# A change to a kernel

A Trainium2 kernel in raw Bass. Each change is traced through the code before it is run; then its result is given, and at the end why.

## The inputs

From the reference program:

~~~python
D_MODEL = 1024
BATCH = 1
SEQ = 256
DEPTH = 2
ATTN_HEADS = 8
ATTN_HEAD_DIM = 64
ATTN_V_DIM = 2 * ATTN_HEAD_DIM
ATTN_WIDTH = ATTN_HEADS * ATTN_V_DIM
Q_BLOCK = 128
NUM_BUCKETS = 32
MAX_DISTANCE = 128
SSM_INNER = 2 * D_MODEL
SSM_HEAD_DIM = 64
SSM_HEADS = SSM_INNER // SSM_HEAD_DIM
SSM_GROUPS = 4
SSM_STATE = 128
SSM_CONV = 5
SSM_CHUNK = 128
SSM_CONV_CH = SSM_INNER + 2 * SSM_GROUPS * SSM_STATE
MOE_GROUPS = 4
MOE_EXPERTS_PER_GROUP = 8
MOE_EXPERTS = MOE_GROUPS * MOE_EXPERTS_PER_GROUP
MOE_TOPK = 2
MOE_FF = 512
MOE_BLOCK = 128
Q_COLS = ATTN_HEADS * 2 * ATTN_HEAD_DIM
K_COLS = ATTN_HEADS * 2 * ATTN_HEAD_DIM
V_COLS = ATTN_WIDTH
Z_COLS = SSM_INNER
XBC_COLS = SSM_CONV_CH
DT_COLS = 2 * SSM_HEADS
GATE_COLS = D_MODEL
SPLITS = list(np.cumsum([Q_COLS, K_COLS, V_COLS, Z_COLS, XBC_COLS, DT_COLS, GATE_COLS]))
IN_COLS = Q_COLS + K_COLS + V_COLS + Z_COLS + XBC_COLS + DT_COLS + 2 * GATE_COLS
RMS_EPS = 1e-6
_drawn_inputs = setup_inputs
def setup_inputs(seed: int = 0) -> dict:
    key = jax.random.key(seed)
    ks = jax.random.split(key, 26)
    f32 = jnp.float32
    L = DEPTH
    def nrm(k, shape, scale):
        return jax.random.normal(k, shape, f32) * scale
    dt0 = jnp.exp(jax.random.uniform(ks[9], (L, 2, SSM_HEADS), f32, math.log(1e-3), math.log(1e-1)))
    return {
        "x": nrm(ks[0], (BATCH, SEQ, D_MODEL), 1.0),
        "norm1_g": 1.0 + nrm(ks[1], (L, D_MODEL), 0.02),
        "w_in": nrm(ks[2], (L, D_MODEL, IN_COLS), D_MODEL ** -0.5),
        "qk_norm_g": 1.0 + nrm(ks[3], (L, 2, ATTN_HEAD_DIM), 0.02),
        "lambda_qk": nrm(ks[4], (L, 4, ATTN_HEAD_DIM), 0.1),
        "attn_head_norm_g": 1.0 + nrm(ks[5], (L, ATTN_V_DIM), 0.02),
        "rel_bias": nrm(ks[6], (NUM_BUCKETS, ATTN_HEADS), 0.5),
        "conv_w": nrm(ks[7], (L, SSM_CONV, SSM_CONV_CH), SSM_CONV ** -0.5),
        "conv_b": nrm(ks[8], (L, SSM_CONV_CH), 0.02),
        "dt_bias": dt0 + jnp.log(-jnp.expm1(-dt0)),
        "a_log": jnp.log(jax.random.uniform(ks[10], (L, 2, SSM_HEADS), f32, 1.0, 16.0)),
        "d_skip": 1.0 + nrm(ks[11], (L, SSM_HEADS), 0.1),
        "ssm_norm_g": 1.0 + nrm(ks[12], (L, SSM_INNER), 0.02),
        "w_attn_out": nrm(ks[13], (L, ATTN_WIDTH, D_MODEL), ATTN_WIDTH ** -0.5),
        "w_ssm_out": nrm(ks[14], (L, SSM_INNER, D_MODEL), SSM_INNER ** -0.5),
        "w_out": nrm(ks[15], (L, D_MODEL, D_MODEL), D_MODEL ** -0.5),
        "norm2_g": 1.0 + nrm(ks[16], (L, D_MODEL), 0.02),
        "w_router_group": nrm(ks[17], (L, D_MODEL, MOE_GROUPS), D_MODEL ** -0.5),
        "b_router_group": nrm(ks[18], (L, MOE_GROUPS), 0.01),
        "w_router_expert": nrm(ks[19], (L, D_MODEL, MOE_EXPERTS), D_MODEL ** -0.5),
        "b_router_expert": nrm(ks[20], (L, MOE_EXPERTS), 0.01),
        "w_exp_gate": nrm(ks[21], (L, MOE_EXPERTS, D_MODEL, MOE_FF), D_MODEL ** -0.5),
        "w_exp_up": nrm(ks[22], (L, MOE_EXPERTS, D_MODEL, MOE_FF), D_MODEL ** -0.5),
        "w_exp_down": nrm(ks[23], (L, MOE_EXPERTS, MOE_FF, D_MODEL), MOE_FF ** -0.5),
    }
def setup_inputs(seed=0):
    import zlib
    import numpy as np
    out = dict(_drawn_inputs(seed))
    spreads = {}
    factors = {'b_router_group': 3.927}
    for name, (base, spread) in spreads.items():
        noise = np.random.default_rng([zlib.crc32(name.encode()), seed]).standard_normal(out[name].shape)
        drawn = base * np.exp(spread * noise) if base else spread * noise
        out[name] = jnp.asarray(drawn.astype(out[name].dtype))
    for name, factor in factors.items():
        out[name] = (out[name] * factor).astype(out[name].dtype)
    return out
~~~

## The kernel

This version passes the check below. Parts that the changes do not touch are left out, as marked.

~~~python
from contextlib import ExitStack
import numpy as np
import concourse.bass as bass
from concourse import mybir
F32 = mybir.dt.float32
F32R = mybir.dt.float32r
BF16 = mybir.dt.bfloat16
I32 = mybir.dt.int32
ALU = mybir.AluOpType
ACT = mybir.ActivationFunctionType
AX = mybir.AxisListType.X
P = 128
D = 1024
DEPTH = 2
TT = 2
KD = D // P
# ... lines 17 to 20 left out
INNER = 2 * D
# ... lines 22 to 40 left out
FB = XB + 6
CHUNKS = 8
HIGHS = 4
# ... lines 44 to 54 left out
REST = (FB + 3) * CHUNKS
# ... lines 56 to 180 left out
class Phase:
    def __init__(self, layer, unit=None, group=None):
        self.layer, self.unit, self.group = layer, unit, group
        self.made = {}
    def plan(self, key):
        return (MIX_PLAN if self.unit is None else UNIT_PLAN)[key]
class Signal:
    def __init__(self, sem, mixer, unit, step=1, credit=0):
        self.sem, self.mixer, self.unit, self.step, self.credit = sem, mixer, unit, step, credit
    def at(self, ph, k):
        v = k * self.step + self.credit
        if ph.unit is not None:
            return self.sem, v + ph.unit * (self.unit * self.step)
        return self.sem, v + ph.layer * (self.mixer * self.step)
    def up(self, ph):
        ph.made[self] = ph.made.get(self, 0) + 1
        return self.sem, self.step
    def made(self, ph):
        return self.at(ph, ph.made[self])
def encoder(nc, x, columns, shared, w_router, w_dt, w_mix, rel_bias, w_exp_gate, w_exp_up, w_exp_down, out):
# ... lines 201 to 204 left out
    with ExitStack() as ctx:
# ... lines 206 to 241 left out
        high = view(slot_at[3] + 2048, HIGHS, COLS, dt=F32R)
        Z = view(slot_at[4], TT, INNER)
# ... lines 244 to 257 left out
        S = view(r_q, TT, PER_GROUP * CAP, dt=F32R)
# ... lines 259 to 276 left out
        junk = view(r_v, 2 * D)
# ... lines 278 to 304 left out
        lamc = sb("lamc", [P, 2, DEPTH])
# ... lines 306 to 309 left out
        vcols = [sb(f"vcol{i}", [P, R1 + R2]) for i in range(DEPTH)]
# ... lines 311 to 318 left out
        small = sb("small", [P, 48])
# ... lines 320 to 345 left out
        def in_layers(name, *how, **more):
            return [sig(f"{name}_{i}", *how, **more) for i in range(DEPTH)]
# ... lines 348 to 364 left out
        sumsq = sig("sumsq", 3 * 2 + 8 + 1 + 2, 0)
        rs_in = sig("rs_in", 8, 0)
# ... lines 367 to 372 left out
        shifted = [once(f"shifted_{i}") for i in range(DEPTH)]
# ... lines 374 to 389 left out
        z_done = sig("z_done", 8, 0)
# ... lines 391 to 414 left out
        def fill(ph, *key):
            bank, n = ph.plan(key)
            sem_ = fills(ph)[bank].up(ph)
            assert ph.made[fills(ph)[bank]] == n, key
# ... lines 419 to 451 left out
        def highs(chunk):
            h = high[:, chunk % HIGHS, :]
            return h.rearrange("p (k c) -> p k c", k=4) if XB <= chunk // CHUNKS < FB else h
        def chunk_free(ph, chunk):
            use = CHUNK_USE[chunk - HIGHS]
# ... lines 457 to 459 left out
        def check_made(ph, signals):
            for name, s in signals.items():
                want = s.mixer if ph.unit is None else s.unit
                assert ph.made.get(s, 0) == want, (name, ph.made.get(s, 0), want)
        block = ctx.enter_context(nc.Block())
        @block.sync
        def _(sp):
# ... lines 467 to 479 left out
                    sp.dma_start(dst, src).then_inc(*small_in.up(ph))
                sp.dma_start(dtw[:, :, :].rearrange("p k c -> p (k c)"), lr(w_dt).rearrange("a p c -> p (a c)")
                             ).then_inc(*dtw_in.up(ph))
            def layer(l, last):
                ph = Phase(l)
                def lr(a):
                    return a[ds(l, 1)]
                blocks = [w_mix[ds(l * BLOCKS + b, 1)].rearrange("a p f -> p (a f)") for b in range(BLOCKS)]
                def load(j, kind, e):
                    n, slot = expert_block(j, kind, e)
                    src = (w_exp_gate, w_exp_up, w_exp_down)[kind][ds(l * EXPERTS + 2 * j + e, 1)]
                    to = (slot4 if kind == 2 else slot8)[slot]
                    sp.dma_start(to.rearrange("p k f -> p (k f)"), src.rearrange("a p f -> p (a f)")
                                 ).then_inc(*loaded[slot].up(ph))
                def load_part(n, part, parts, signal=None):
                    slot, width = ORDER[n % SLOTS], SLOT // parts
                    cols = slice(part * width, (part + 1) * width)
                    src = (w_exp_gate, w_exp_up, w_exp_down)[n % 6 // 2][ds(l * EXPERTS + 2 * (n // 6) + n % 2, 1)]
                    to = (slot4 if n % 6 // 2 == 2 else slot8)[slot]
                    sp.dma_start(to.rearrange("p k f -> p (k f)")[:, cols], src.rearrange("a p f -> p (a f)")[:, cols]
                                 ).then_inc(*(signal or loaded[slot]).up(ph))
                def used(n):
                    j, kind = n // 6, n % 6 // 2
                    return full(ph, *(("g", j), ("u", j), ("y2", j, 1))[kind])
                for i, src in enumerate(blocks):
                    if i < RING:
                        sp.wait_ge(*filled[0 if i else 1].at(ph, 0))
                    else:
                        sp.wait_ge(*full(ph, *BLOCK_USE[i - RING]))
                    sp.dma_start(slot8[i % RING].rearrange("p k c -> p (k c)"), src).then_inc(*loaded[i % RING].up(ph))
                    if l == 0 and i == RING - 1:
                        vectors(0, ph)
                    if i == RING + 1:
                        sp.wait_ge(*filled[4].at(ph, 0))
                        sp.wait_ge(s_skew, 16)
                        sp.dma_start(BT, bass.AP(table_dram.tensor, 0, [[1, P], [WIN, HEADS], [1, 384]])
# ... lines 516 to 521 stand in the diff
                        load(0, 0, 1)
                        load(0, 2, 0)
                sp.wait_ge(*full(ph, "wa", 1, 1))
                load(0, 1, 0)
                sp.wait_ge(*full(ph, "wo", 0, 1))
                load(0, 1, 1)
                sp.wait_ge(*full(ph, "wo", 1, 1))
                load(0, 2, 1)
                load(1, 0, 0)
                load(1, 0, 1)
                sp.wait_ge(*full(ph, "lgT"))
                load(1, 1, 0)
                for part in range(4):
                    sp.wait_ge(*(quarter_used.at(ph, part + 1) if part < 3 else full(ph, "g", 0)))
                    for n in (SLOTS, SLOTS + 1):
                        load_part(n, part, 4)
                for part in range(2):
                    sp.wait_ge(*(full(ph, "u", 0) if part else quarter_used.at(ph, 4)))
                    for n in (SLOTS + 2, SLOTS + 3):
                        load_part(n, part, 2)
                for n in range(SLOTS + 4, 6 * ALL_PAIRS - 4):
                    sp.wait_ge(*used(n - SLOTS))
                    load(n // 6, n % 6 // 2, n % 2)
                    if n == 2 * SLOTS:
                        sp.wait_ge(*flag_ready.at(ph, 1))
                        sp.sem_inc(s_anchor, 1)
                        over = sp.value_load(flag[0:1, 0:1], min_val=0, max_val=1)
                        if not last:
                            channel_vectors(l + 1, Phase(l + 1))
                            vectors(l + 1, Phase(l + 1))
                for kind in (1, 2):
                    first = 6 * (ALL_PAIRS - 1) + 2 * kind
                    for n in (first, first + 1):
                        sp.wait_ge(*used(n - SLOTS))
                    for part in range(QUARTERS):
                        for n in (first, first + 1):
# ... lines 558 to 570 left out
            def up(ph, j, s):
                sp.dma_start(slot8[s].rearrange("p k f -> p (k f)"), w_exp_up[expert(ph, j, s)].rearrange("a p f -> p (a f)")
                             ).then_inc(*over_loaded[ph.layer][s].up(ph))
# ... lines 574 to 590 left out
            for l in range(DEPTH):
                layer(l, l == DEPTH - 1)
            rows = out.rearrange("b (t p) d -> p (b t) d", p=P)
            for t in range(TT):
                for n in range(2):
                    cols = slice(n * COLS, (n + 1) * COLS)
                    sp.wait_ge(*out_of(Phase(DEPTH - 1), "s", ALL_PAIRS - 1, t, n))
# ... lines 598 to 600 left out
        def _(pe):
            for b in range(8):
                pe.sem_inc(filled[b].sem, 1)
                for i in range(DEPTH):
# ... lines 605 to 608 left out
            pe.matmul(PS[0:HEADS, 7, :], rel[:, :], oh.rearrange("p a b -> p (a b)"),
                      start=True, stop=True).then_inc(s_tab, 1)
            def keep_busy(count):
                for _ in range(count):
                    pe.matmul(PS[:, 3, :], identb[:, :], maskb[:, 0:1, :].to_broadcast([P, 4, P]),
                              start=True, stop=True, skip_group_check=True)
            def transpose2(ph, src, key):
                pe.wait_ge(*free(ph, *key))
                for t in range(TT):
                    ins = pe.transpose(bank(ph, *key)[:, t * P:(t + 1) * P], src(t), ident[:, :])
                ins.then_inc(*fill(ph, *key))
            def part_product(ph, keys, chunk, k, last, xh, xl):
                if k == 0:
                    for key in keys:
                        pe.wait_ge(*free(ph, *key))
                pe.wait_ge(*low_ready.at(ph, chunk + 1))
                for t, key in enumerate(keys):
                    ts = slice(t * P, (t + 1) * P)
                    o = bank(ph, *key)
                    pe.matmul(o, xh[:, k, ts], highs(chunk), start=(k == 0), stop=False)
                    pe.matmul(o, xh[:, k, ts], weights(low8, chunk), start=False, stop=False)
                    ins = pe.matmul(o, xl[:, k, ts], highs(chunk), start=False, stop=(k == last))
                    if k == last:
                        ins.then_inc(*fill(ph, *key))
                if k < last:
                    ins.then_inc(*chunk_used.up(ph))
            def product(ph, keys, first, blocks, xh, xl, ahead=None, behind=None):
                last = blocks * CHUNKS - 1
                for k in range(blocks * CHUNKS):
                    if ahead:
                        ahead(k)
                    part_product(ph, keys, first * CHUNKS + k, k, last, xh, xl)
                    if behind:
                        behind(k)
            def layer(l):
                ph = Phase(l)
# ... lines 645 to 650 stand in the diff
                def first_block(k):
                    if k < KD // 2:
                        row_turn(k + KD // 2)
                for k in range(KD // 2):
                    row_turn(k)
                def qk_transpose(b):
                    for t in range(TT):
                        pe.wait_ge(*out_of(ph, "p", b, t))
                        pe.wait_ge(*free(ph, "qkT", b, t))
                        for h in range(4):
                            ins = pe.transpose(bank(ph, "qkT", b, t)[:, h * P:(h + 1) * P],
                                               qkn[:, t, h * P:(h + 1) * P], ident[:, :])
                        ins.then_inc(*fill(ph, "qkT", b, t))
                for b in range(PB):
# ... lines 665 to 671 stand in the diff
                        pe.wait_ge(*free(ph, "dtT"))
                        o = bank(ph, "dtT")[0:2 * SSM_HEADS, 0:TT * P]
                        for k in range(KD):
                            pe.matmul(o, dtwh[:, k, :], hTh[:, k, :], start=(k == 0), stop=False)
# ... lines 676 to 681 stand in the diff
                        for t in range(TT):
                            ins = pe.matmul(PS[:, 4, t * 64:(t + 1) * 64], dts[:, t * P:(t + 1) * P], ident[0:64, 0:64],
                                            start=True, stop=True)
                        ins.then_inc(*fill(ph, "dt"))
                    if b == 5:
                        pe.wait_ge(*a_ready.at(ph, 1))
                        pe.wait_ge(*free(ph, "ac"))
                        for t in range(TT):
                            for d in range(2):
                                pe.matmul(PS[:, 5, t * P + d * 32:t * P + (d + 1) * 32], tri[:, d, :],
                                          av[:, t, d * 32:(d + 1) * 32], start=True, stop=True)
                            ins = pe.matmul(PS[:, 5, t * P + 64:t * P + 128], ones[:, :], av[:, t, :],
                                            start=True, stop=True)
                        ins.then_inc(*fill(ph, "ac"))
                    if b == 7:
                        pe.wait_ge(*parts_ready.at(ph, 1))
                        pe.wait_ge(*free(ph, "cum"))
                        for c in range(TT):
                            for d in range(2):
                                n = (2 * c + d) * P
                                ins = pe.matmul(PS[0:3 * SSM_HEADS, 6, n:n + P],
                                                parts[:, c, d].rearrange("p s h -> p (s h)"), identb[:, :],
                                                start=True, stop=True)
                        ins.then_inc(*fill(ph, "cum"))
                for c in range(CT + 3):
                    if c < CT:
                        pe.wait_ge(*free(ph, "x", c))
                        o = bank(ph, "x", c)[:, 0:TT * P]
                        for half in range(2):
                            chunk = XB * CHUNKS + 2 * c + half
                            pe.wait_ge(*low_ready.at(ph, chunk + 1))
                            wh, wl = highs(chunk), weights(low8, chunk)
                            for i in range(4):
                                k = 4 * half + i
                                pe.matmul(o, wh[:, i, :], hTh[:, k, :], start=(k == 0), stop=False)
# ... lines 717 to 762 left out
                def next_gate(k):
                    part_product(ph, [("ga", 1, t) for t in range(TT)], REST + k, k, CHUNKS - 1, hTh, hTl)
# ... lines 765 to 830 left out
                pe.wait_ge(*z_done.at(ph, UNITS_SCAN))
                def scan_transposes(c):
                    for k in (2 * c, 2 * c + 1):
                        transpose2(ph, lambda t: Z[:, t, k * P:(k + 1) * P], ("mT", k))
# ... lines 835 to 858 left out
                    for t in range(TT):
                        pe.wait_ge(*out_of(ph, "wo", k // 4, t))
                    transpose2(ph, lambda t: X[:, t, k * P:(k + 1) * P], ("h2", k))
                def logits(k):
                    if k == 0:
                        pe.wait_ge(*free(ph, "lgT"))
                    pe.wait_ge(*out_of(ph, "h2", k))
                    return pe.matmul(bank(ph, "lgT")[0:36, 0:TT * P], wr[:, k, :], hT[:, k, :],
                                     start=(k == 0), stop=(k == KD - 1))
                def first_rows(k):
                    if 1 <= k <= 4:
                        row_transposes(k - 1)
                    elif k in (5, 6):
                        for i in (2 * (k - 5), 2 * (k - 5) + 1):
                            logits(i)
                product(ph, both("wo", 1), FB + 12, 1, mgTh, mgTl, behind=first_rows)
                for k in range(KD // 2, KD):
                    row_transposes(k)
                for k in range(KD // 2, KD):
                    ins = logits(k)
                ins.then_inc(*fill(ph, "lgT"))
                pe.wait_ge(*out_of(ph, "lgT"))
                pe.wait_ge(*free(ph, "lg"))
                for t in range(TT):
                    ins = pe.matmul(PS[:, 0, t * 36:(t + 1) * 36], lgs[:, t * P:(t + 1) * P], ident[0:36, 0:36],
                                    start=True, stop=True)
                ins.then_inc(*fill(ph, "lg"))
                keep_busy(20)
                pe.wait_ge(*mask_ready.at(ph, 1))
                pe.wait_ge(*free(ph, "rank"))
                msk = maskh
                pe.matmul(PS[:, 1, 0:32], tris[:, :], msk[:, 0, :], start=True, stop=True)
                pe.matmul(PS[:, 1, 32:64], tris[:, :], msk[:, 1, :], start=True, stop=False)
                pe.matmul(PS[:, 1, 32:64], onesb[:, :], msk[:, 0, :], start=False, stop=True)
                pe.matmul(PS[:, 1, 64:96], onesb[:, :], msk[:, 0, :], start=True, stop=False)
                pe.matmul(PS[:, 1, 64:96], onesb[:, :], msk[:, 1, :], start=False, stop=True
# ... lines 895 to 902 stand in the diff
                    with pe.Fori(1, PASSES) as b:
                        with pe.Fori(0, GROUPS) as g:
                            unit(Phase(l, (b - 1) * GROUPS + g, g))
                    all_passed(pe, over_drained[l], Phase(l, UNITS - 1))
            def scatter(ph, j, t):
                for n in range(2):
                    pe.wait_ge(*out_of(ph, "y2", j, n))
                    pe.wait_ge(*out_of(ph, "G", j))
                    pe.wait_ge(*free(ph, "s", j, t, n))
                    o, pick_t = bank(ph, "s", j, t, n), Gm[:, t * P:(t + 1) * P]
                    pe.matmul(o, pick_t, yeh[:, n, :], start=True, stop=False)
                    pe.matmul(o, pick_t, yel[:, n, :], start=False, stop=True
                              ).then_inc(*fill(ph, "s", j, t, n))
            def first_pass(ph):
                def gather(h, i):
                    key = ("xg", h, i)
                    if i == 0:
                        pe.wait_ge(*S_ready.at(ph, h + 1))
                    pe.wait_ge(*free(ph, *key))
                    for k in (2 * i, 2 * i + 1):
                        for t in range(TT):
                            for part in (XNh, XNl):
                                ins = pe.matmul(bank(ph, *key)[:, (k % 2) * HALF:(k % 2 + 1) * HALF],
                                                part[:, t, k * P:(k + 1) * P], S2[h % 2][:, t, :],
                                                start=(t == 0 and part is XNh), stop=(t == TT - 1 and part is XNl))
                    ins.then_inc(*fill(ph, *key))
                def first_gather(i, t, part):
                    for k in (2 * i, 2 * i + 1):
                        ins = pe.matmul(bank(ph, "xg", 0, i)[:, (k % 2) * HALF:(k % 2 + 1) * HALF],
                                        part[:, t, k * P:(k + 1) * P], S2[0][:, t, :],
                                        start=(part is XNh and t == 0 and k % 2 == 0),
                                        stop=(part is XNl and t == TT - 1), skip_group_check=True)
                    return ins
                pe.wait_ge(*xnh_ready.at(ph, 1))
                pe.wait_ge(*S_ready.at(ph, 1))
# ... lines 938 to 1072 left out
            for l in range(DEPTH):
                layer(l)
        @block.scalar
        def _(act):
            def scaled(ph, dst, key, col):
                act.wait_ge(*full(ph, *key))
                nc.scalar.activation(dst, bank(ph, *key)[:, 0:dst.shape[-1]], ACT.Copy,
                                     scale=vcols[ph.layer][:, col:col + 1]).then_inc(*drain(ph, *key))
            def cast(ph, first, count):
                for chunk in range(first, first + count):
                    b, c = divmod(chunk, CHUNKS)
                    if c == 0:
                        act.wait_ge(*loaded[b % RING].at(ph, b // RING + 1))
                    if chunk >= HIGHS:
                        act.wait_ge(*chunk_free(ph, chunk))
                    nc.scalar.activation(highs(chunk), weights(slot8, chunk), ACT.Copy).then_inc(*high_ready.up(ph))
            def high_of(ph, dst, key, scale=None):
                act.wait_ge(*full(ph, *key))
                nc.scalar.activation(dst, bank(ph, *key)[:, 0:TT * P], ACT.Copy,
                                     **({} if scale is None else {"scale": scale})).then_inc(*tile_high.up(ph))
            def layer(l):
                ph = Phase(l)
                vcol = vcols[l]
                if l == 0:
                    act.wait_ge(s_x, 16)
                for t in range(TT):
                    if l:
                        for n in range(2):
                            act.wait_ge(*out_of(Phase(l - 1), "s", ALL_PAIRS - 1, t, n))
                    nc.scalar.activation(sq[:, t * D:(t + 1) * D], X[:, t, :], ACT.Square,
                                         accum_out=small[:, t:t + 1]).then_inc(*sumsq.up(ph))
                if l == 0:
                    act.wait_ge(s_tab, 1)
                    nc.scalar.activation(rtab.rearrange("p a b -> p (a b)"), PS[0:HEADS, 7, :], ACT.Copy
                                         ).then_inc(s_tabc, 1)
                cast(ph, 0, HIGHS)
# ... lines 1109 to 1114 stand in the diff
                        act.wait_ge(*full(ph, "qkT", b, t))
                        nc.scalar.activation(dst[:, 4 * (b % 2):4 * (b % 2) + 4, t * P:(t + 1) * P],
# ... lines 1117 to 1123 stand in the diff
                    if b == 1:
                        act.wait_ge(*dtw_in.at(ph, 1))
                        nc.scalar.activation(dtwh.rearrange("p k h -> p (k h)"), dtw.rearrange("p k h -> p (k h)"),
                                             ACT.Copy).then_inc(*dtwh_ready.up(ph))
                    if b == 3:
                        act.wait_ge(*full(ph, "dtT"))
                        nc.scalar.activation(dts, bank(ph, "dtT")[0:2 * SSM_HEADS, 0:TT * P], ACT.Copy
                                             ).then_inc(*drain(ph, "dtT"))
                    for t in range(TT):
                        act.wait_ge(*full(ph, "p", b, t))
                        if b < 4:
                            if b:
                                act.wait_ge(*rs_in.at(ph, 1 + b))
                            nc.scalar.activation(sq[:, t * COLS:(t + 1) * COLS], bank(ph, "p", b, t), ACT.Square
                                                 ).then_inc(*sumsq.up(ph))
                        elif b == 4:
                            nc.scalar.activation(V[:, t, 0:COLS], bank(ph, "p", b, t), ACT.Copy
                                                 ).then_inc(*drain(ph, "p", b, t))
                        else:
                            nc.scalar.activation(Z[:, t, (b - 5) * COLS:(b - 4) * COLS], bank(ph, "p", b, t),
                                                 ACT.Silu).then_inc(*drain(ph, "p", b, t))
                        if b < PB - 1 or t == 0:
                            cast(ph, nxt + 2 + t, 1)
                    if b == 4:
                        act.wait_ge(*soft.at(ph, 1))
                        nc.scalar.activation(tmp[2], tmp[1], ACT.Exp, scale=-1.0).then_inc(*softa.up(ph))
                        act.wait_ge(*small_in.at(ph, 2))
                        nc.scalar.activation(bc_al, bc_al, ACT.Exp).then_inc(*softa.up(ph))
                        cast(ph, nxt + 4, 1)
                        act.wait_ge(*soft.at(ph, 2))
                        nc.scalar.activation(tmp[4], tmp[3], ACT.Ln).then_inc(*softa.up(ph))
                        nc.scalar.activation(small[:, 8:10], small[:, 6:8], ACT.Exp).then_inc(*softa.up(ph))
                        cast(ph, nxt + 5, 1)
                        act.wait_ge(*soft.at(ph, 3))
                        nc.scalar.activation(tmp[7], tmp[7], ACT.Ln).then_inc(*softa.up(ph))
                        cast(ph, nxt + 6, 1)
                    elif b < PB - 1:
                        cast(ph, nxt + 4, 3)
                    if 1 <= b <= 4:
                        qk_out(b - 1)
                    if b < PB - 1:
                        cast(ph, nxt + 7, 1)
# ... lines 1166 to 1173 left out
                for c in range(CT + 3):
                    if c + 1 < CT:
                        n = XB * CHUNKS + 2 * (c + 1)
                        cast(ph, n + (c == 0), 2 - (c == 0))
                    elif c == CT - 1:
                        cast(ph, FB * CHUNKS, 2)
                    elif c == CT:
                        cast(ph, FB * CHUNKS + 2, 2)
# ... lines 1182 to 1194 left out
                for i in range(ATT + 2):
                    j, q = i // 2, i % 2
                    c, g = j // SSM_GROUPS, j % SSM_GROUPS
                    if i >= 2:
                        e = i - 2
                        act.wait_ge(*full(ph, "o", e))
                        nc.scalar.activation(YA[:, e % 2, (e // 2) * P:(e // 2 + 1) * P], bank(ph, "o", e)[:, 0:P],
                                             ACT.Copy, scale=small[:, 24 + 2 * (e % 2):25 + 2 * (e % 2)]
# ... lines 1203 to 1213 left out
                                ins = nc.scalar.activation(to[:, ns], PS[:, 4 + d, ns], ACT.Exp,
                                                           bias=ebias[:, c, hc:hc + 1])
                        ins.then_inc(*L_ready.up(ph))
                        if i < TT:
                            act.wait_ge(*full(ph, "cb", i))
                            nc.scalar.activation(cbt[:, i * SSM_GROUPS:(i + 1) * SSM_GROUPS, :].rearrange("p g l -> p (g l)"),
                                                 bank(ph, "cb", i), ACT.Copy).then_inc(*drain(ph, "cb", i))
                    if 0 <= i - 1 < ATT:
                        e = i - 1
                        act.wait_ge(*full(ph, "aT", e))
                        if e >= 2:
                            act.wait_ge(*full(ph, "o", e - 2))
                        nc.scalar.activation(atT[:, e % 2, :], bank(ph, "aT", e)[:, 0:TT * P], ACT.Copy
                                             ).then_inc(*drain(ph, "aT", e))
                    if i < ATT:
                        act.wait_ge(*nmx_ready.at(ph, i + 1))
                        for m in range(2):
                            ins = nc.scalar.activation(lg[:, i % 2, m, :], lg[:, i % 2, m, :], ACT.Exp,
                                                       bias=small[:, 16 + 2 * (i % 2) + m:17 + 2 * (i % 2) + m],
                                                       accum_out=small[:, 20 + 2 * (i % 2) + m:21 + 2 * (i % 2) + m])
                        ins.then_inc(*p_ready.up(ph))
                    for name, b, k in (() if i else tuple(feed(-1))) + tuple(feed(i)):
                        cast(ph, b * CHUNKS + k + HIGHS, 1)
                        if k == CHUNKS - 1:
                            for t in range(TT):
                                dst = {"v1": V[:, t, COLS:], "ga": sga[0][:, t, :], "gm": sgm[0][:, t, :]}[name]
                                act.wait_ge(*full(ph, name, 0, t))
                                nc.scalar.activation(dst, bank(ph, name, 0, t), ACT.Copy
                                                     ).then_inc(*drain(ph, name, 0, t))
                    if i < ATT and q == 0:
                        act.wait_ge(*full(ph, "st", j))
                        if j:
                            act.wait_ge(*full(ph, "off", j - 1))
                        nc.scalar.activation(stb[:, :], bank(ph, "st", j), ACT.Copy).then_inc(*drain(ph, "st", j))
                cast(ph, REST + 4, 2)
# ... lines 1249 to 1263 stand in the diff
                        nc.scalar.activation(to[:, t, :], bank(ph, name, 1, t), ACT.Sigmoid
                                             ).then_inc(*drain(ph, name, 1, t))
                sigmoid("ga", sga[1])
                for c in range(CHUNKS):
                    cast(ph, REST + 12 + c, 1)
                    for k in (2 * c, 2 * c + 1):
                        high_of(ph, ymTh[:, k, :], ("mT", k), vcol[:, GS + k:GS + k + 1])
                sigmoid("gm", sgm[1])
                for name, to in (("ga", sga[0]), ("gm", sgm[0])):
# ... lines 1273 to 1279 stand in the diff
                cast(ph, REST + 44, 22)
                for k in range(KD // 2):
                    high_of(ph, mgTh[:, k, :], ("gT", k))
                cast(ph, REST + 66, 6)
                for k in range(KD // 2, KD):
                    high_of(ph, mgTh[:, k, :], ("gT", k))
                cast(ph, REST + 72, 8)
                for n in range(2):
                    for t in range(TT):
                        act.wait_ge(*out_of(ph, "wo", n, t))
                        nc.scalar.activation(sq[:, (2 * n + t) * COLS:(2 * n + t + 1) * COLS],
                                             X[:, t, n * COLS:(n + 1) * COLS], ACT.Square,
                                             accum_out=small[:, 2 * n + t:2 * n + t + 1]).then_inc(*sumsq.up(ph))
                    for k in ((4, 6, 7) if n else (0, 2)):
                        scaled(ph, hT[:, k, :], ("h2", k), G2 + k)
                act.wait_ge(*full(ph, "lgT"))
                nc.scalar.activation(lgs, bank(ph, "lgT")[0:36, 0:TT * P], ACT.Copy).then_inc(*drain(ph, "lgT"))
                act.wait_ge(*r_ready.at(ph, 1))
                act.wait_ge(*sumsq.made(ph))
                for t in range(TT):
                    ins = nc.scalar.activation(XNh[:, t, :], X[:, t, :], ACT.Copy, scale=st[:, 64 + t:65 + t])
                ins.then_inc(*xnh_ready.up(ph))
                def gathered_out(h, i):
                    act.wait_ge(*full(ph, "xg", h, i))
                    for k in (2 * i, 2 * i + 1):
                        ins = nc.scalar.activation(xgT2[h % 2][:, k, :],
                                                   bank(ph, "xg", h, i)[:, (k % 2) * HALF:(k % 2 + 1) * HALF],
                                                   ACT.Copy, scale=vcol[:, G2 + k:G2 + k + 1])
                    ins.then_inc(*drain(ph, "xg", h, i))
                for i in (0, 2):
                    gathered_out(0, i)
                act.wait_ge(*soft.at(ph, 4))
                nc.scalar.activation(rs4[:, 1], rs4[:, 0], ACT.Exp).then_inc(*rexp.up(ph))
                act.wait_ge(*soft.at(ph, 5))
                nc.scalar.activation(r1[:, 5, :], r1[:, 4, :], ACT.Exp).then_inc(*rexp.up(ph))
                check_made(ph, {"high_ready": high_ready, "tile_high": tile_high, "sumsq": sumsq, "u_ready": u_ready,
# ... lines 1316 to 1365 left out
            for l in range(DEPTH):
                layer(l)
        @block.vector
        def _(dve):
            v = nc.vector
            for b in range(8):
                dve.sem_inc(drained[b].sem, 1)
                for i in range(DEPTH):
# ... lines 1374 to 1376 left out
            for i in range(DEPTH):
                v.memset(lamc[:, 0, i:i + 1], lam_init(i)).then_inc(s_const, 1)
                v.memset(lamc[:, 1, i:i + 1], 1.0 - lam_init(i)).then_inc(s_const, 1)
            dve.wait_ge(s_const, 2 * DEPTH)
            dve.wait_ge(s_pool, POOL_CONSTS)
            def head_scales(ph):
                def link(ins):
                    ins.then_inc(*lam_step.up(ph))
                    dve.wait_ge(*lam_step.made(ph))
                dve.wait_ge(*small_in.at(ph, 2))
                link(v.tensor_tensor(small[:, 12:13], vcols[ph.layer][:, GHN:GHN + 1],
                                     lamc[:, 1, ds(ph.layer, 1)], ALU.mult))
                for i in range(2):
                    link(v.tensor_tensor(bc_lq[:, 2 * i, :], bc_lq[:, 2 * i, :], bc_lq[:, 2 * i + 1, :], ALU.mult))
                    link(v.tensor_reduce(small[:, 6 + i:7 + i], bc_lq[:, 2 * i, :], AX, ALU.add))
                check_made(ph, {"lam": lam_step})
            def layer(l):
                ph = Phase(l)
                def link(ins):
                    ins.then_inc(*dve_step.up(ph))
                    dve.wait_ge(*dve_step.made(ph))
                def rsqrt(n, count, width, done=None):
                    var, half, y, a, r = (st[:, o:o + n] for o in (0, 16, 32, 48, 64))
                    v.tensor_scalar(var, var, 1.0 / width, EPS, ALU.mult, ALU.add).then_inc(*rs_in.up(ph))
                    dve.wait_ge(*rs_in.made(ph))
                    link(v.tensor_scalar(half.bitcast(I32), var.bitcast(I32), 1, None, ALU.logical_shift_right))
                    link(v.tensor_scalar(y.bitcast(I32), half.bitcast(I32), -1.0, 1597463007.0, ALU.mult, ALU.add))
                    for step in range(3):
# ... lines 1405 to 1408 left out
                        if step == 2 and done:
                            ins.then_inc(*done.up(ph))
                            dve.wait_ge(*done.made(ph))
# ... lines 1412 to 1424 left out
                def norm_rows(count, sums, done):
                    dve.wait_ge(*sumsq.at(ph, sums))
                    link(v.tensor_copy(st[:, 0:TT], small[:, 0:TT]))
# ... lines 1428 to 1437 left out
                for b in range(4):
                    for t in range(TT):
                        dve.wait_ge(*sumsq.at(ph, 2 + 2 * b + t + 1))
# ... lines 1441 to 1463 left out
                dve.wait_ge(*soft.made(ph))
# ... lines 1465 to 1478 left out
                link(v.tensor_tensor(small[:, 10:11], small[:, 9:10], small[:, 8:9], ALU.subtract))
                link(v.tensor_tensor(small[:, 10:11], small[:, 10:11], lamc[:, 0, ds(l, 1)], ALU.subtract))
# ... lines 1481 to 1488 left out
                def in_parts(to, ready):
# ... lines 1490 to 1494 left out
                    dve.wait_ge(*ready.made(ph))
# ... lines 1496 to 1517 left out
                for i in range(ATT + 2):
                    j, q = i // 2, i % 2
                    c, g = j // SSM_GROUPS, j % SSM_GROUPS
                    if 0 <= i - 1 < ATT:
                        e = i - 1
                        rr = small[:, 24 + 2 * (e % 2):26 + 2 * (e % 2)]
# ... lines 1524 to 1526 left out
                        link(v.reciprocal(rr, small[:, 20 + 2 * (e % 2):22 + 2 * (e % 2)]))
                        rho = small[:, 28 + e % 2:29 + e % 2]
                        link(v.scalar_tensor_tensor(out=rho, in0=rr[:, 1:2], scalar=small[:, 10:11],
                                                    in1=small[:, 20 + 2 * (e % 2):21 + 2 * (e % 2)],
# ... lines 1531 to 1536 left out
                    if i < ATT:
# ... lines 1538 to 1546 left out
                        v.tensor_reduce(small[:, 16 + 2 * (i % 2):18 + 2 * (i % 2)], lg[:, i % 2], AX, ALU.max,
# ... lines 1548 to 1554 left out
                    if i < ATT:
# ... lines 1556 to 1558 left out
                        if q:
                            d = 1 - c
                            dve.wait_ge(*full(ph, "off", j))
                            if j >= 2:
                                dve.wait_ge(*z_done.at(ph, j - 1))
# ... lines 1564 to 1576 left out
                dve.wait_ge(*sumsq.at(ph, 11))
                link(v.tensor_reduce(st[:, 0:16], junk.rearrange("p (h d) -> p h d", d=P), AX, ALU.add))
# ... lines 1579 to 1586 left out
                dve.wait_ge(*sumsq.at(ph, 13))
                link(v.tensor_copy(st[:, 0:TT], small[:, 0:TT]))
# ... lines 1589 to 1600 left out
                for h in range(HEADS):
                    low_of(yaTh[:, h, :], yaTl[:, h, :], ("yT", h), KD + XT + h + 1, small[:, 12:13])
# ... lines 1603 to 1623 left out
                dve.wait_ge(*sumsq.at(ph, 17))
                link(v.tensor_tensor(st[:, 0:TT], small[:, 0:TT], small[:, TT:2 * TT], ALU.add))
# ... lines 1626 to 1703 left out
                for j in range(ALL_PAIRS):
# ... lines 1705 to 1717 left out
                    if j == ALL_PAIRS // 2 and l + 1 < DEPTH:
                        head_scales(Phase(l + 1))
                add(ph, ALL_PAIRS - 1)
                check_made(ph, {"dve_step": dve_step, "rs_in": rs_in, "xn_ready": xn_ready, "soft": soft,
# ... lines 1722 to 1755 left out
            def unit(ph):
# ... lines 1757 to 1765 left out
                dve.wait_ge(*over_step[ph.layer].made(ph))
                dve.wait_ge(*over_S[ph.layer].made(ph))
# ... lines 1768 to 1785 left out
            for l in range(DEPTH):
                layer(l)
        @block.gpsimd
        def _(pool):
            g_ = nc.gpsimd
            made = [0]
            def const(ins):
                made[0] += 1
                ins.then_inc(s_pconst, 1)
                pool.wait_ge(s_pconst, made[0])
# ... lines 1796 to 1824 left out
            def layer(l):
# ... lines 1826 to 1836 left out
                low(2 * CHUNKS, FB * CHUNKS + HIGHS)
# ... lines 1838 to 1850 left out
                def finish(j):
                    c, g = j // SSM_GROUPS, j % SSM_GROUPS
                    z_ = Z[:, c, g * COLS:(g + 1) * COLS]
                    pool.wait_ge(*out_of(ph, "y", j))
                    g_.tensor_tensor(z_, z_, ybuf[:, j % 2, :], ALU.mult).then_inc(*z_done.up(ph))
                def fed(i):
                    for _, b, k in (() if i else tuple(feed(-1))) + tuple(feed(i)):
                        low(b * CHUNKS + k + HIGHS, b * CHUNKS + k + HIGHS + 1)
# ... lines 1859 to 1882 left out
                low(REST + HIGHS, BLOCKS * CHUNKS)
                check_made(ph, {"low_ready": low_ready, "xd": xd_ready, "xD": xD_ready, "yo": yo_ready, "z": z_done})
            for l in range(DEPTH):
# ... lines 1886 to 1892 left out
def laid_out(inputs):
    a = {name: np.asarray(v) for name, v in inputs.items()}
    def by_partition(w):
        return w.reshape(DEPTH, -1, P).transpose(0, 2, 1)
# ... lines 1897 to 1900 left out
    a["shared"] = np.concatenate([a[n].reshape(DEPTH, -1) for n in ("dt_bias", "a_log", "d_skip", "b_router_group",
                                                                    "b_router_expert", "lambda_qk")], axis=1)
    def rows_by_partition(w):
        return w.reshape(DEPTH, KD, P, -1).transpose(0, 2, 1, 3).reshape(DEPTH, P, -1)
# ... lines 1905 to 1911 left out
    a["w_mix"] = np.concatenate(parts, axis=1).reshape(DEPTH * BLOCKS, P, SLOT)
    for name in ("w_exp_gate", "w_exp_up", "w_exp_down"):
        w = a[name]
        w = w.reshape(DEPTH * EXPERTS, w.shape[2] // P, P, w.shape[3]).transpose(0, 2, 1, 3)
        a[name] = w.reshape(DEPTH * EXPERTS, P, SLOT)
# ... lines 1917 to 1935 left out
~~~

## The check

Each version is built for the chip and then run in the instruction-level simulator with its race detector on. The run must end, and the outputs must be finite and agree with the reference within bounds. A version can fail by a data race, a semaphore race, a deadlock, NaN or inf, wrong values, a read of memory that it has not written, or a refusal by the build. The simulator fills memory that was never written with NaN and refuses most reads of bytes that still belong to an earlier tile.

## Change 1, to the kernel above

~~~diff
--- before.py
+++ after.py
@@ -516,6 +516,7 @@
                                      ).then_inc(*bt_in.up(ph))
                     if i == FB + 7:
                         sp.wait_ge(*full(ph, "mT", XT - 1))
+                        sp.wait_ge(*sumsq.at(ph, 13))
                         load(0, 0, 0)
                     if i == FB + 11:
                         sp.wait_ge(*full(ph, "ws", 1, 1))
@@ -645,6 +646,8 @@
                 if l == 0:
                     keep_busy(24)
                     pe.wait_ge(s_tabc, 1)
+                else:
+                    keep_busy(9)
                 pe.wait_ge(*xn_ready.at(ph, 2))
                 def row_turn(k):
                     transpose2(ph, lambda t: XN[:, t, k * P:(k + 1) * P], ("hT", k))
@@ -665,7 +668,7 @@
                     product(ph, [("p", b, t) for t in range(TT)], b, 1, hTh, hTl,
                             ahead=None if b else lambda k: pe.wait_ge(*out_of(ph, "hT", k)),
                             behind=None if b else first_block)
-                    if 1 <= b <= 4:
+                    if 1 <= b <= 4 and b != 2:
                         qk_transpose(b - 1)
                     if b == 2:
                         pe.wait_ge(*dtwl_ready.at(ph, 1))
@@ -676,6 +679,7 @@
                             pe.matmul(o, dtwh[:, k, :], hTl[:, k, :], start=False, stop=False)
                             ins = pe.matmul(o, dtwl[:, k, :], hTh[:, k, :], start=False, stop=(k == KD - 1))
                         ins.then_inc(*fill(ph, "dtT"))
+                        qk_transpose(1)
                     if b == 3:
                         pe.wait_ge(*out_of(ph, "dtT"))
                         pe.wait_ge(*free(ph, "dt"))
@@ -895,8 +899,6 @@
                           ).then_inc(*fill(ph, "rank"))
                 keep_busy(5)
                 over = first_pass(ph)
-                if l + 1 < DEPTH:
-                    keep_busy(26)
                 check_made(ph, {f"filled{b}": filled[b] for b in range(8)} | {"chunk_used": chunk_used})
                 with pe.If(over > 0):
                     all_passed(pe, drained, ph)
@@ -1109,6 +1111,8 @@
                 act.wait_ge(*columns_in.at(ph, 1))
                 for k in range(KD):
                     high_of(ph, hTh[:, k, :], ("hT", k), vcol[:, G1 + k:G1 + k + 1])
+                    if k >= KD // 2:
+                        cast(ph, HIGHS + k - KD // 2, 1)
                 def qk_out(b):
                     dst = qT if b < 2 else kT
                     for t in range(TT):
@@ -1117,7 +1121,6 @@
                                              bank(ph, "qkT", b, t).rearrange("p (h t) -> p h t", h=4), ACT.Copy,
                                              scale=vcol[:, GQ + b // 2:GQ + b // 2 + 1]
                                              ).then_inc(*drain(ph, "qkT", b, t))
-                cast(ph, HIGHS, HIGHS)
                 for b in range(PB):
                     nxt = (b + 1) * CHUNKS
                     cast(ph, nxt, 2)
@@ -1249,15 +1252,7 @@
                 act.wait_ge(*out_of(ph, "o", ATT - 1))
                 act.wait_ge(*out_of(ph, "o", ATT - 2))
                 nc.scalar.activation(junk, YA.rearrange("p t d -> p (t d)"), ACT.Square).then_inc(*sumsq.up(ph))
-                cast(ph, REST + 6, 2)
-                act.wait_ge(*rs_in.at(ph, 6))
-                act.wait_ge(*z_done.at(ph, 8))
-                for t in range(TT):
-                    if t:
-                        act.wait_ge(*sumsq.made(ph))
-                    nc.scalar.activation(junk, Z[:, t, :], ACT.Square, accum_out=small[:, t:t + 1]
-                                         ).then_inc(*sumsq.up(ph))
-                cast(ph, REST + 8, 4)
+                cast(ph, REST + 6, 6)
                 def sigmoid(name, to):
                     for t in range(TT):
                         act.wait_ge(*full(ph, name, 1, t))
@@ -1273,7 +1268,15 @@
                     act.wait_ge(*out_of(ph, name, 0, 1))
                     both = to.rearrange("p t c -> p (t c)")
                     nc.scalar.activation(both, both, ACT.Sigmoid).then_inc(*gate_ready.up(ph))
-                cast(ph, REST + 20, 16)
+                act.wait_ge(*rs_in.at(ph, 6))
+                act.wait_ge(*z_done.at(ph, 8))
+                for t in range(TT):
+                    cast(ph, REST + 20 + 3 * t, 3)
+                    if t:
+                        act.wait_ge(*sumsq.made(ph))
+                    nc.scalar.activation(junk, Z[:, t, :], ACT.Square, accum_out=small[:, t:t + 1]
+                                         ).then_inc(*sumsq.up(ph))
+                cast(ph, REST + 26, 10)
                 for h in range(HEADS):
                     cast(ph, REST + 36 + h, 1)
                     high_of(ph, yaTh[:, h, :], ("yT", h), small[:, 12:13])
~~~

### Trace

1. The diff, in order.
 - SP, i == FB+7: adds a wait for sumsq 13 before load(0,0,0).
 - PE, layer start: `else: keep_busy(9)`, writing PSUM bank 3. At the layer end, keep_busy(26) goes.
 - PE, b == 2: qk_transpose(1) moves behind the dtT product (banks of "qkT",1,t and "dtT").
 - ACT: cast of chunks 4..7 is spread over high_of hT 4..7 (high, high_ready, tile_high).
 - ACT: both Z squares (junk, small[:,0:2], sumsq 12 and 13) move from after cast REST+6..7 to between casts REST+20..25, with their rs_in and z_done waits.

2. Chunk order. high_ready is counted by chunk, so is any chunk skipped or swapped? At the start, old: 0..3, then 4..7; new: 0..3, then 4, 5, 6, 7 after k = 4..7, then 8 from `cast(ph, nxt, 2)`. At the end, new: REST+6..11, 12..19 in the c loop, 20..22, 23..25, 26..35, then 36+h. The sequence is contiguous and each chunk appears once. Chunk 4 has c = 4, so it needs no loaded wait beyond chunk 0's.

3. Can the interleaved early casts lock? PE issues row_turn(0..3), then part k=0, then row_turn(4), and so on. ACT at k=4 waits full("hT",4), issued behind part 0; its cast(4) waits for chunk 0, which part 0 consumes. At k=5: hT 5 comes behind part 1, and cast(5) needs chunk 1. At k=7: behind part 3, chunk 3. Part 4 needs low_ready 5, which needs cast(4), already passed before high_of 5, and out_of(hT,4), which needs high_of 4. Parts 0..3 need only chunks 0..3 and hT 0..3, all before this on ACT. No cycle arises.

4. keep_busy. Bank 3 is written without a free wait; could the DVE still be reading it? The old keep_busy(26) followed `over = first_pass(ph)` directly, with no wait between. The new nine matmuls come after the same point, plus the If, whose taken path first runs all_passed on drained and ends with all_passed on over_drained. On the untaken path, PE stands in the same state of waits as the old 26 did, and the DVE can only be further on. The next layer's xn_ready wait still follows. identb and maskb are the operands used before. No exposure is added.

5. qk_transpose(1) behind dtT. Program order at b=2 becomes: product, wait dtwl_ready, wait free dtT, dtT matmuls, qk_transpose(1). Does dtT depend on transposing block 1?
 - ACT makes dtwh at the start of b == 1, and drains dtT at b == 3. ACT's qk_out(1) comes in b == 2 after casts 28..30, which need chunks 24..26, used in PE's b=3 product; PE reaches that after qk_transpose(1). At PE b=3 the wait out_of dtT needs ACT past qk_out(1) and casts 32, 33 (chunks 28, 29, in the same b=3 product). This closes.
 - The making of dtwl is among lines left out. A lock needs it placed behind something that must follow qkT 1, such as the DVE's overwrite of qkn for b=2. It cannot lie behind the b=3 rows, as the passing kernel would then have locked; a place at b ≤ 1 would match ACT's dtwh at b == 1. Open, but narrow.
 - fill asserts the planned count per bank. MIX_PLAN is not shown; if dtT and qkT 1 shared a bank, the assertion would fire at build. dt, ac and cum use banks 4, 5 and 6, but the banks of dtT and qkT are not printed. Open.

6. The Z squares: counts. sumsq up to YA: 2 + 8 + 1 = 11; Z: 12, 13; wo: 14..17. The total `3 * 2 + 8 + 1 + 2` = 17 holds, and DVE waits 11, 13 and 17 keep their meaning. All these increments come from ACT, and t = 1 still waits for 12 before overwriting junk. rs_in 6 (norm1 one, qk four, heads the sixth) still precedes the first Z square, so the DVE's tensor_reduce of junk, issued before that link, is finished. That protection moved with the block.

7. Who overwrites Z? Z is `view(slot_at[4], TT, INNER)`, 2*2048 fp32 = 16 KiB. Formerly the squares stood before ymTh high_of, so full("mT", XT-1) covered much of their reading; now they read Z after all mT work. load(0,0,0) is the first printed load of that stage and now waits for 13. The next loads are later on SP's queue, so they inherit the wait. PE transposes and ACT squares only read Z, and reads do not conflict in SBUF. The writer, Pool's finish, is closed by z_done 8.

8. Can SP's new wait lock? Before it, SP has issued block FB+7. ACT's second square needs casts to REST+25, that is (FB+3)*8+25, chunk 1 of block FB+6, already issued. Chunk REST+25 needs REST+21 consumed, block FB+5. No block after FB+7 is needed, so SP does not hold ACT.

9. The DVE side. The DVE stops at sumsq 13 on its in-order queue, while ACT now has cast REST+20 before the first square. chunk_free(REST+20) requires chunk REST+16, the first ws chunk after ga (REST..+7) and gm (REST+8..+15). That product needs ymTl k=0, made by the DVE. Do the sixteen ymT low_of calls stand before `dve.wait_ge(*sumsq.at(ph, 13))` or after? yaT's stand after, at KD+XT+h+1; ymT's are in the lines left out on one side or the other, 1579 to 1586 or 1589 to 1600. If before, everything flows: ACT high, DVE low, ws, casts, squares, DVE rsqrt for the ws results. If after, ACT and DVE wait on each other for ever. The added SP wait shows that the late squares were thought through against mT, and the row scale is only needed on ws outputs, since high_of scales ymTh by vcol alone; so lows before the statistic are consistent. It cannot be proved from the printed lines.

10. yT work: ACT's yaTh follows cast REST+36, well after the squares; the DVE's yaT lows follow 13. PE's yT transposes cannot be needed for REST+16..21 if their printed consumer order holds. This adds no cycle.

11. small and junk. small[:,0:2] is next written by the wo squares after out_of wo, which the DVE reaches only past its copy at 13. junk is 8 KiB at r_v; while ymT and the gates are handled it must hold nothing else. V's readers ended before the YA square wrote junk. Whether another view in the omitted lines sits on r_v is not visible; nothing printed places one there.

12. Weighing. All printed counts, orders and waits close. The residue lies in omitted lines: the place of the ymT lows (deadlock), dtwl's place (deadlock), the plan's banks (build), r_v aliases (race). No printed line shows a fault. The riskiest new access is the late read of Z, closed by `sp.wait_ge(*sumsq.at(ph, 13))`. The forecast is a pass, with a deadlock round sumsq 13 as the main alternative.

Verdict before the run: it passes the check (chance of passing: 71 in 100).

### Result

The version passed the check. It also gave the right result on a Trainium2 chip.

## Why change 1 passed

A near version failed with a data race:

~~~text
RaceCondition: Single-core race (core 0)
READ(view25_73) without proper synchronization with prior op WRITE(view6_54) that updates loaded4 to 16, but this READ only waited on loaded4 >= 0. The prior op is SDMA packets on HWDGE queue of SP (qSPDynamicHW) engines 0,1,2,3,4,5,6,7,8,9,10,11,12,13,14,15 (#31 on engine 0).
Prior Instruction I-185 :  SP DMACopy wait:S[filled7]>=14 out=[dt.float32@view6_54_set:[[4096, 128], [1, 4096]]] in=[dt.float32@in_w_exp_gate_dram_set:[[4096, 128], [1, 4096]]] queue=qSPDynamicHW mode=Copy oob_is_err=True cce_op=AluOpType.bypass single_packet=False ant_dge_precooked=True  update:S[loaded4]+=16
[cut]
~~~

From that version to this one:

~~~diff
--- before.py
+++ after.py
@@ -517,4 +517,5 @@
                     if i == FB + 7:
                         sp.wait_ge(*full(ph, "mT", XT - 1))
+                        sp.wait_ge(*sumsq.at(ph, 13))
                         load(0, 0, 0)
                     if i == FB + 11:
~~~

The most fragile place is slot 4. The code gives `Z = view(slot_at[4], TT, INNER)`, and `load(0, 0, 0)` brings the first expert gate weights into a slot while ScalarE may still be squaring Z.

Change 1 moves both `nc.scalar.activation(junk, Z[:, t, :], ACT.Square, ...)` behind the ymT work, the first behind the cast of `REST + 22` and the second behind that of `REST + 25`. The wait `full(ph, "mT", XT - 1)` only tells SP that PE has transposed Z. It no longer stands behind the squares; before the move, likely, it did, because later mT banks needed ScalarE copies issued after the squares.

`sp.wait_ge(*sumsq.at(ph, 13))` closes this. The increments are 2 + 8 + 1 up to YA, then 12 and 13 from the two Z squares, so the DMA starts only when both have finished reading.

The near version lacks just that line. Its message names I-185, an SP copy from `in_w_exp_gate_dram_set` that waits only for `filled7>=14` and updates `loaded4`, against an unsynchronized read of `view25_73`. The reader's engine is not printed; likely it is a Z square.

The rule, from the code and the message: a DMA that reuses a buffer must be ordered behind every remaining read by a compute engine, here by a wait for that read or by one that implies it. The added wait does not lock, since the squares need blocks only up to FB+6, and SP has already issued FB+7.

The trace in hindsight. Steps 7 and 8 decided it: step 7 found Z's late readers and the wait that covers them, step 8 showed that the wait cannot hold up ScalarE's casts. 

Steps 5, 9 and 11 rested on left-out lines: the place of dtwl's making, the bank plan, the place of the ymT lows, and views on r_v. The pass settles that the plan's assertion held and that neither feared deadlock occurred in the simulator; no race on junk was reported. The separate chip run gave the right result. Step 9's argument from intent, "shows that the late squares were thought through", was a guess, and not what closed the risk.

To carry over. When a read is moved later in a kernel that reuses buffers, find the next DMA into those bytes and check that its wait covers the moved read's completion, directly or through another engine's signal, then check that the new wait needs nothing issued behind it on the same queue.
